# A change to a kernel

A Trainium2 kernel in raw Bass. Each change is traced through the code before it is run; then its result is given, and at the end why.

## The inputs

From the reference program:

~~~python
D_MODEL = 1024
BATCH = 1
SEQ = 256
DEPTH = 1
D_MIX = D_MODEL
D_CONV = D_MIX // 2
CONV_GROUPS = 8
CONV_GROUP_DIM = D_CONV // CONV_GROUPS
CONV_WIDTH = 3
GDN_HEADS = 4
GDN_HEAD_DIM = (D_MIX - D_CONV) // GDN_HEADS
GDN_WIDTH = GDN_HEADS * GDN_HEAD_DIM
GDN_CONV_WIDTH = 4
GDN_CHUNK = 64
D_FF = 2816
NORM_EPS = 1e-6
D_IN_PROJ = 3 * D_CONV + 4 * GDN_WIDTH + 2 * GDN_HEADS
CONV_DIM = 1024
CONV_KERNEL = 31
N_HEADS = 8
QK_NOPE_DIM = 128
QK_ROPE_DIM = 64
V_HEAD_DIM = 128
Q_LORA_RANK = 384
KV_LORA_RANK = 256
ROPE_THETA = 10000.0
Q_BLOCK = 128
D_FF_2 = 4 * D_MODEL
N_BRANCHES = 2
EPS = 1e-6
IN_WIDTHS = (2 * CONV_DIM, Q_LORA_RANK, KV_LORA_RANK, QK_ROPE_DIM, N_BRANCHES * D_MODEL)
IN_DIM = sum(IN_WIDTHS)
IN_SPLIT = tuple(int(v) for v in np.cumsum(IN_WIDTHS)[:-1])
_drawn_inputs = setup_inputs
def setup_inputs(seed=0):
    out = dict(first_inputs(seed))
    for name, value in second_inputs(seed + 1).items():
        if name != "x":
            out[name + "_2"] = value
    return out
def setup_inputs(seed=0):
    import zlib
    import numpy as np
    out = dict(_drawn_inputs(seed))
    spreads = {}
    factors = {'gdn_A_log': 3.783,
     'gdn_dt_bias': 8.0,
     'gdn_out_norm': 3.848,
     'ffn2_norm': 3.378,
     'b_ada_2': 3.886,
     'g_pre_mix_2': 7.503,
     'g_post_mix_2': 8.0,
     'g_pre_mlp_2': 8.0,
     'g_post_mlp_2': 8.0,
     'conv_b_2': 52.902,
     'conv_norm_g_2': 7.974,
     'conv_norm_b_2': 64.0,
     'q_norm_g_2': 8.0,
     'kv_norm_g_2': 8.0}
    for name, (base, spread) in spreads.items():
        noise = np.random.default_rng([zlib.crc32(name.encode()), seed]).standard_normal(out[name].shape)
        drawn = base * np.exp(spread * noise) if base else spread * noise
        out[name] = __import__('jax').numpy.asarray(drawn.astype(out[name].dtype))
    for name, factor in factors.items():
        out[name] = (out[name] * factor).astype(out[name].dtype)
    return out
~~~

## The kernel

This version passes the check below. Parts that the changes do not touch are left out, as marked.

~~~python
from contextlib import ExitStack
import numpy as np
import concourse.bass as bass
from concourse import mybir
F32 = mybir.dt.float32
F32R = mybir.dt.float32r
BF16 = mybir.dt.bfloat16
I32 = mybir.dt.int32
ACT = mybir.ActivationFunctionType
ALU = mybir.AluOpType
AX_X = mybir.AxisListType.X
P = 128
T = 256
D = 1024
KT = D // P
# ... lines 16 to 29 left out
ROPE = 64
# ... lines 31 to 114 left out
def slab_plan():
# ... lines 116 to 123 left out
    plan.extend([("mix_out", n) for n in range(4)])
# ... lines 125 to 136 left out
SEQUENCES = {
    "x_high": (("n1_xh", 8), ("n2_xh", 8), ("mo_xh", 4), ("n3_xh", 8), ("h_xh", 8), ("c_xh", 8), ("h2_xh", 8)),
    "x_low": (("n1_xl", 8), ("n2_xl", 8), ("mo_xl", 4), ("n3_xl", 8), ("h_xl", 8), ("c_xl", 8), ("h2_xl", 8)),
# ... lines 140 to 164 left out
FIRST = {}
# ... lines 166 to 201 left out
def two_blocks(nc, a):
    with ExitStack() as ctx:
# ... lines 204 to 211 left out
        resid = sb("resid", [P, KT, T])
        xh = sb("xh", [P, KT, T], F32R)
        xl = sb("xl", [P, KT, T], F32R)
# ... lines 215 to 239 left out
        ps = [ctx.enter_context(nc.psum_tensor(f"ps{i}", [P, 512], F32)) for i in range(8)]
# ... lines 241 to 250 left out
        def pair(ap):
            return ap.rearrange("p (m t) -> p m t", m=2)
# ... lines 253 to 270 left out
        cb = tiles(w_cb, 4)
# ... lines 272 to 319 left out
        def S(name):
            name = SHARED.get(name, (name, 0))[0]
            if name not in named:
                named[name] = sem("s_" + name)
            return named[name]
        def at(name, count):
            return S(name), count + SHARED.get(name, (name, 0))[1]
# ... lines 327 to 329 left out
        taken = sem("taken")
# ... lines 331 to 340 left out
        def _(sp):
# ... lines 342 to 347 left out
            def wide(s, slot_of, w, c0):
                free(s)
                sp.dma_start(slot(slot_of, KT), rows[w][:, :, bass.ds(c0, 256)]).then_inc(slot_loaded[slot_of % SLOTS], 16)
# ... lines 351 to 357 left out
            def ffn(name, w_in, w_out, start):
                s0 = FIRST[name + "_gate"]
                wide(s0, s0, w_in, 0)
                wide(s0 + 1, s0 + 1, w_in, D_FF)
                modulation(0 if name == "ffn1" else FF_STEPS - 1 + ADA_MIX)
                for k in range(1, start):
                    s = s0 + 3 * k - 1
                    wide(s, s, w_in, 256 * k)
                    wide(s + 1, s + 1, w_in, D_FF + 256 * k)
                    deep(s + 2, s + 2, w_out, k - 1)
                with sp.Fori(0, FF_STEPS - start) as i:
                    s = s0 + 3 * start - 1
                    wide(s + i * 3, s, w_in, i * 256 + 256 * start)
                    wide(s + 1 + i * 3, s + 1, w_in, i * 256 + (D_FF + 256 * start))
# ... lines 372 to 377 left out
            for n, c0 in enumerate(MIX_COL):
# ... lines 379 to 385 left out
                else:
                    wide(s, s, "w_mix_in", c0)
# ... lines 388 to 390 left out
            for n in range(4):
                wide(FIRST["mix_out"] + n, FIRST["mix_out"] + n, "w_mix_out", 256 * n)
# ... lines 393 to 397 left out
            for s in range(FIRST["glu"], FIRST["mlp_in"]):
                phase, n = PLAN[s]
                if phase == "glu":
                    wide(s, s, "w_in_2", 1024 * (n % 2) + 256 * (n // 2))
                elif phase in column:
                    w, c0 = column[phase]
                    wide(s, s, w, c0 + 256 * n)
                elif phase == "lat" and n < 2:
                    wide(s, s, "w_in_2", gq + 256 * n)
# ... lines 407 to 426 left out
            wide(s0, s0, "w_mlp_in_2", 0)
            with sp.Fori(0, (MLP_STEPS - 1) // SLOTS) as i:
                for r in range(SLOTS):
                    s = s0 + 1 + 2 * r
                    wide(s + i * 6, s, "w_mlp_in_2", i * 768 + 256 * (r + 1))
# ... lines 432 to 439 left out
        def _(pool):
# ... lines 441 to 457 left out
            def squares(n, ready, dst):
                for b in range(4):
                    pool.wait_ge(*at(ready, b + 1))
                    pool.tensor_tensor(dst[:, 2 * b:2 * b + 2, :], resid[:, 2 * b:2 * b + 2, :], resid[:, 2 * b:2 * b + 2, :],
# ... lines 462 to 471 left out
            pool.wait_ge(*at("mix_evac", 13))
# ... lines 473 to 485 left out
            pool.tensor_tensor(cc[:, :, :], cc[:, :, :], cb[:, :, :], ALU.mult).then_inc(S("short_y"), 1)
# ... lines 487 to 542 left out
            for name, tag in (("y", "x3_last"), ("z", "x4_last")):
# ... lines 544 to 546 left out
                pool.tensor_tensor(resid[:, 6:8, :], resid[:, 6:8, :], qn[:, 6:8, :], ALU.add).then_inc(S(tag), 1)
        @block.scalar
        def _(act):
            st = Steps(act, s_astep)
            def cast(s):
                act.wait_ge(slot_loaded[s % SLOTS], landed(s))
                if s >= SLOTS:
                    act.wait_ge(taken, s - SLOTS + 1)
                n = slab_floats(s)
                act.activation(wh[:, s % SLOTS, 0:n], raw[:, s % SLOTS, 0:n], ACT.Copy).then_inc(high_done, 1)
            def cast_in_loop(s, i, per, count):
                act.wait_ge(slot_loaded[s % SLOTS], i * (16 * count) + landed(s))
                act.wait_ge(taken, i * per + (s - SLOTS + 1))
                act.activation(wh[:, s % SLOTS, :], raw[:, s % SLOTS, :], ACT.Copy).then_inc(high_done, 1)
            def norm_in(n, ready, gain):
                for t in range(KT):
                    if t % 2 == 0:
                        act.wait_ge(*at(ready, t // 2 + 1))
                    act.activation(xh[:, t, :], resid[:, t, :], ACT.Copy, scale=col(gain, t)).then_inc(S(n + "_xh"), 1)
# ... lines 566 to 568 left out
            def ffn(name):
# ... lines 570 to 573 left out
                def round_hidden(count):
                    act.wait_ge(*at(name + "_h", count))
                    act.activation(fh[:, :, :], pair(hid[:, 3, :]), ACT.Copy).then_inc(S(name + "_fh"), 1)
# ... lines 577 to 584 left out
                with act.Fori(0, FF_STEPS - 1) as i:
# ... lines 586 to 589 left out
                    act.wait_ge(taken, i * 3 + (s + 3))
# ... lines 591 to 643 left out
            st(act.activation(a_log[:, 0:1], a_log[:, 0:1], ACT.Exp))
            act.activation(small[0:4, 2, :], small[0:4, 1, :], ACT.Exp).then_inc(S("ab_exp"), 1)
            act.wait_ge(*at("ab_one", 1))
            act.activation(small[0:4, 4, :], small[0:4, 3, :], ACT.Ln).then_inc(S("ab_ln"), 1)
            act.activation(beta_row[0:4, :], small[0:4, 5, :], ACT.Sigmoid).then_inc(S("beta"), 1)
            cast(s0 + 7 + 3)
            cast(s0 + 8 + 3)
            for n in range(2):
                act.wait_ge(*at("g_spread", n + 1))
                act.activation(g_row[:, 2 * n:2 * n + 2, :], pair(ps[n][:, :]), ACT.Copy).then_inc(S("g_row"), 1)
            cast(s0 + 9 + 3)
            act.wait_ge(*at("dt_diff", 1))
            act.activation(dt_mat, dt_mat, ACT.Exp).then_inc(S("dt_exp"), 1)
            act.activation(cols[:, 16:20], cols[:, 4:8], ACT.Exp).then_inc(S("g_exp"), 1)
            act.activation(cols[:, 20:24], cols[:, 24:28], ACT.Exp).then_inc(S("g_exp"), 1)
            act.activation(exp_g, g_row[:, :, CH:2 * CH], ACT.Exp).then_inc(S("g_exp"), 1)
            cast(s0 + 10 + 3)
            act.wait_ge(*at("v_turned", 2))
            for u in range(UNITS):
                act.activation(v_beta[:, u * P:(u + 1) * P], ps[2 + u // 4][:, (u % 4) * P:(u % 4 + 1) * P], ACT.Copy,
                               scale=cols[:, 8 + u:9 + u]).then_inc(S("v_nat"), 1)
            cast(s0 + 11 + 3)
            act.wait_ge(*at("cols_ready", 1))
            act.wait_ge(*at("at_done", 1))
            act.wait_ge(*at("k_turned", 2))
            for u in range(UNITS):
                dst = k_dec[:, u * P:(u + 1) * P] if u < 4 else k_be[:, (u - 4) * P:(u - 3) * P]
                scale = cols[:, 20 + u:21 + u] if u < 4 else cols[:, 28 + u - 4:29 + u - 4]
                act.activation(dst, ps[2 + u // 4][:, (u % 4) * P:(u % 4 + 1) * P], ACT.Copy, scale=scale)\
                    .then_inc(S("k_nat"), 1)
            cast(s0 + 12 + 3)
            with act.Fori(0, LEVELS) as i:
                act.wait_ge(*at("inv_x", i * 2 + 2))
                act.activation(x_mat[:, 512:1024], ps[1][:, :], ACT.Copy).then_inc(S("inv_xa"), 1)
            act.wait_ge(*at("w_mm", 1))
            act.activation(x_mat[:, 0:512], ps[1][:, :], ACT.Copy).then_inc(S("w_t"), 1)
            root("short", ps[6][0:8, 0:T], small[0:8, 6, :], 64)
            act.wait_ge(*at("s_mm", 1))
            act.activation(state, ps[2][:, :], ACT.Copy).then_inc(S("state"), 1)
            act.wait_ge(*at("o_mm", 1))
            act.activation(o_t[:, :, 0:CH], tiles(ps[3][:, :], 4), ACT.Copy).then_inc(S("o_t"), 1)
            cast(s0 + 13 + 3)
            act.wait_ge(*at("o_mm", 2))
            act.activation(o_t[:, :, CH:2 * CH], tiles(ps[2][:, :], 4), ACT.Copy).then_inc(S("o_t"), 1)
            act.wait_ge(*at("o_t", 2))
            act.activation(sq[:, 0:4, :], o_t[:, :, :], ACT.Square).then_inc(S("o_sq"), 1)
            cast(s0 + 14 + 3)
            root("o", ps[3][0:8, 0:T], small[0:8, 6, :], DH)
            for n in range(2):
                act.wait_ge(*at("mix_evac", 14 + n))
                act.activation(gz[:, 2 * n:2 * n + 2, :], gz[:, 2 * n:2 * n + 2, :], ACT.Silu).then_inc(S("gz_silu"), 1)
            for n in range(2):
                act.wait_ge(*at("short_out", n + 1))
                act.wait_ge(taken, FIRST["mix_out"])
                act.activation(xh[:, 2 * n:2 * n + 2, :], cb[:, 2 * n:2 * n + 2, :], ACT.Copy).then_inc(S("mo_xh"), 1)
            for n in range(2):
                act.wait_ge(*at("gdn_out", n + 1))
                act.activation(xh[:, 4 + 2 * n:6 + 2 * n, :], o_t[:, 2 * n:2 * n + 2, :], ACT.Copy).then_inc(S("mo_xh"), 1)
            for n in range(4):
                cast(FIRST["mix_out"] + n + 3)
            norm_in("n3", "mix_resid", "ffn2_norm")
            root("n3", ps[6][:, 0:T], std[:, :], D)
            ffn("ffn2")
            for t in range(KT):
                act.wait_ge(*at("ffn2_resid", t // 2 + 1))
                act.activation(qn[:, t, :], resid[:, t, :], ACT.Square, scale=col("final_norm", t)).then_inc(S("fg_sq"), 1)
            root("f", ps[6][:, 0:T], std[:, :], D)
            act.wait_ge(*at("m2", 1))
            act.activation(kr, kr_raw, ACT.Sqrt, scale=1.0 / D, bias=eps).then_inc(S("g_std"), 1)
            for t in range(KT):
                act.wait_ge(*at("h_f", t + 1))
                act.activation(xh[:, t, :], kn[:, t, :], ACT.Identity, bias=ada[:, t:t + 1]).then_inc(S("h_xh"), 1)
            for n in range(4):
                s = FIRST["glu"] + 2 * n
                cast(s + 3)
                act.wait_ge(taken, s + 2)
                if n:
                    act.wait_ge(*at("glu", n))
                act.activation(hid[:, 0, :], ps[5 + 2 * (n % 2)][:, :], ACT.Sigmoid).then_inc(S("glu_sig"), 1)
                cast(s + 4)
            act.wait_ge(*at("angles", 1))
            act.activation(sines, sines, ACT.Sin).then_inc(S("rope_tables"), 1)
            act.activation(cosines, cosines, ACT.Sin).then_inc(S("rope_tables"), 1)
            s = FIRST["lat"]
            for n in range(3):
                cast(s + n + 3)
                act.wait_ge(taken, s + n + 1)
                bank = ps[4 + n % 2]
                if n < 2:
                    act.activation(lat[:, 2 * n:2 * n + 2, :], pair(bank[:, :]), ACT.Copy).then_inc(S("lat"), 1)
                else:
                    act.activation(lat[:, 4, :], bank[:, 0:T], ACT.Copy).then_inc(S("lat"), 1)
                    act.activation(kr_raw, bank[:, T:2 * T], ACT.Copy).then_inc(S("lat"), 1)
            act.wait_ge(*at("lat", 4))
            act.activation(lat_sq, lat[:, :, :], ACT.Square).then_inc(S("lat_sq"), 1)
            def gate_logits(phase, n, bank):
                s = SLAB_OF[phase, n]
                cast(s + 3)
                act.wait_ge(taken, s + 1)
                act.activation(gate_mem[phase][:, 2 * n:2 * n + 2, :], pair(bank[:, :]), ACT.Copy).then_inc(S("logits"), 1)
            gate_logits("gate_b", 0, ps[5])
# ... lines 745 to 747 left out
            for t in range(5):
                act.wait_ge(*at("lat_n", 1))
                gain = col("q_norm_g_2", t) if t < 3 else col("kv_norm_g_2", t - 3)
                act.activation(yh[:, t, :], lat[:, t, :], ACT.Copy, scale=gain).then_inc(S("lat_yh"), 1)
            gate_logits("gate_b", 1, ps[4])
            gate_logits("gate_b", 2, ps[5])
            for n in range(3):
                s = FIRST["uq"] + n
                cast(s + 3)
                act.wait_ge(taken, s + 1)
                dst = qn[:, 4 * n:4 * n + 4, :] if n < 2 else qr_raw[:, :, :]
                for b in range(2):
                    act.activation(dst[:, 2 * b:2 * b + 2, :], pair(ps[2 * n + b][:, :]), ACT.Copy).then_inc(S("q"), 1)
            s = FIRST["ukv"]
            cast(s + 3)
            act.wait_ge(taken, s + 1)
            for b, bank in enumerate(KEY_BANKS):
                act.activation(kn[:, 2 * b:2 * b + 2, :], pair(ps[bank][:, :]), ACT.Copy).then_inc(S("k"), 1)
            cast(s + 4)
            act.wait_ge(taken, s + 2)
            act.wait_ge(*at("lat_yl", 5))
            for b, bank in enumerate(VALUE_BANKS):
                act.activation(v[:, b // 2, (b % 2) * 512:(b % 2 + 1) * 512], ps[bank][:, :], ACT.Copy).then_inc(S("v"), 1)
# ... lines 771 to 780 left out
            def attn_scale(h):
                c = 8 * (h % 2)
                act.wait_ge(*at("att_inv", h + 1))
                st(act.activation(prob[h % 2][:, 0:P], prob[h % 2][:, 0:P], ACT.Copy, scale=att_col[:, c + 6:c + 7]))
                act.activation(prob[h % 2][:, P:3 * P], prob[h % 2][:, P:3 * P], ACT.Copy, scale=att_col[:, c + 7:c + 8])\
                    .then_inc(S("att_norm"), 1)
            def attn_probs(h):
                act.wait_ge(*at("att_turned", h + 1))
                act.activation(prob_t[h % 2], ps[2 + h % 2][:, 0:3 * P], ACT.Copy).then_inc(S("att_pt"), 1)
            def attn_out(h):
                act.wait_ge(*at("att_o", h + 1))
                if h == 0:
                    act.wait_ge(taken, FIRST["ukv"] + 2)
                act.activation(yh[:, h, :], ps[4 + h % 2][:, 0:T], ACT.Copy).then_inc(S("o_yh"), 1)
# ... lines 795 to 817 left out
            for t in range(KT):
# ... lines 819 to 822 left out
                act.activation(xh[:, t, :], conv[:, t, :], ACT.Copy).then_inc(S("c_xh"), 1)
# ... lines 824 to 826 left out
            for n in range(4):
                cast(FIRST["conv_out"] + n + 3)
                act.wait_ge(*at("mixed", n + 1))
                act.activation(yh[:, 2 * n:2 * n + 2, :], kn[:, 2 * n:2 * n + 2, :], ACT.Copy).then_inc(S("w_yh"), 1)
            for n in range(4):
                s = FIRST["w_out"] + n
                act.wait_ge(taken, s + 1)
                act.activation(conv[:, 2 * n:2 * n + 2, :], pair(ps[4 + n % 2][:, :]), ACT.Copy).then_inc(S("y"), 1)
# ... lines 835 to 839 left out
            for b in range(4):
                act.wait_ge(*(at("x3", b + 1) if b < 3 else at("x3_last", 1)))
                act.activation(v_sq[:, 2 * b:2 * b + 2, :], resid[:, 2 * b:2 * b + 2, :], ACT.Square).then_inc(S("x3_sq"), 1)
            root("x3", ps[7][:, 0:T], std[:, :], D)
            cast(FIRST["w_out"] + 3 + 3)
            for t in range(KT):
                act.wait_ge(*at("h2_f", t + 1))
                act.activation(xh[:, t, :], qn[:, t, :], ACT.Identity, bias=ada[:, 24 + t:25 + t]).then_inc(S("h2_xh"), 1)
            s0 = FIRST["mlp_in"]
            def square(count):
                act.wait_ge(*at("mlp_relu", count))
                act.activation(fh[:, :, :], pair(hid[:, 0, :]), ACT.Square).then_inc(S("mlp_fh"), 1)
            cast(s0 + 3)
            square(1)
            with act.Fori(0, (MLP_STEPS - 1) // SLOTS - 1) as i:
                for r in range(SLOTS):
                    s = s0 + 1 + 2 * r
                    cast_in_loop(s + 3, i, 6, 2)
                    act.wait_ge(taken, i * 6 + (s + 2))
                    square(i * 3 + (r + 2))
                    cast_in_loop(s + 4, i, 6, 2)
            for k in range(MLP_STEPS - SLOTS, MLP_STEPS):
# ... lines 862 to 864 left out
                act.wait_ge(taken, s + 2)
# ... lines 866 to 868 left out
            for n in range(4):
                act.wait_ge(*at("z_bank", n + 1))
                act.activation(v_sq[:, 2 * n:2 * n + 2, :], pair(ps[n][:, :]), ACT.Square).then_inc(S("z_sq"), 1)
            root("z", ps[6][:, 0:T], std[:, :], D)
            for n, (half, tk) in enumerate(OUT_ORDER):
                act.wait_ge(*at("turned", n + 1))
                act.activation(upad_out[:, tk, half * 512:(half + 1) * 512], ps[4 + n % 2 + 2 * (n // 2)][:, :], ACT.Copy)\
                    .then_inc(S("out_ready"), 1)
        @block.vector
        def _(dve):
# ... lines 879 to 888 left out
            def norm_in(n, gain):
                for t in range(KT):
                    dve.wait_ge(*at(n + "_xh", t + 1))
                    dve.scalar_tensor_tensor(xl[:, t, :], resid[:, t, :], col(gain, t), xh[:, t, :].bitcast(F32),
# ... lines 893 to 897 left out
            def scaled(dst, bank, r=rstd):
                return dve.tensor_tensor(dst, pair(bank[:, :]), spread(r[:, :], 2), ALU.mult)
            def ffn(name, n):
                s0 = FIRST[name + "_gate"]
                def gate(s, count):
                    dve.wait_ge(taken, s + 1)
                    scaled(pair(hid[:, 0, :]), ps[4]).then_inc(S(name + "_gate"), 1)
                def up(s, count):
                    dve.wait_ge(taken, s + 1)
                    scaled(pair(hid[:, 2, :]), ps[5]).then_inc(S(name + "_up"), 1)
# ... lines 908 to 911 left out
                def rest(count):
                    dve.wait_ge(*at(name + "_fh", count))
                    dve.tensor_tensor(fl[:, :, :], pair(hid[:, 3, :]), fh[:, :, :].bitcast(F32), ALU.subtract)\
# ... lines 915 to 937 left out
                dve.wait_ge(taken, s + 1)
                for b in range(4):
                    dve.scalar_tensor_tensor(resid[:, 2 * b:2 * b + 2, :], pair(ps[b][:, :]), 0.5,
                                             resid[:, 2 * b:2 * b + 2, :], ALU.mult, ALU.add).then_inc(S(name + "_resid"), 1)
# ... lines 942 to 944 left out
            for b in range(4):
                dve.tensor_copy(resid[:, 2 * b:2 * b + 2, :], pair(ps[4 + b][:, :])).then_inc(S("x_in"), 1)
# ... lines 947 to 963 left out
            def evac(n, dst):
                dve.wait_ge(taken, s0 + n + 1)
                scaled(dst, ps[4 + n % 2]).then_inc(S("mix_evac"), 1)
                dve.wait_ge(*at("mix_evac", n + 1))
# ... lines 968 to 982 left out
            dve.wait_ge(taken, s0 + MIX_AB + 1)
# ... lines 984 to 987 left out
            dve.tensor_scalar(small[0:4, 0, :], small[0:4, 0, :], a_log[:, 1:2], None, ALU.add).then_inc(S("mix_evac"), 1)
            dve.wait_ge(*at("mix_evac", MIX_AB + 1))
# ... lines 990 to 1019 left out
            for b in range(4):
                dve.tensor_tensor(qkv[:, 2 * b:2 * b + 2, :], qkv[:, 2 * b:2 * b + 2, :], pair(ps[b][:, :]), ALU.mult)\
# ... lines 1022 to 1024 left out
            for b in range(2):
                dve.wait_ge(*at("b_spread", b + 1))
                dve.tensor_tensor(kb[:, 2 * b:2 * b + 2, :], k_n[:, 2 * b:2 * b + 2, :], pair(ps[2 + b][:, :]), ALU.mult)\
# ... lines 1028 to 1060 left out
            evac(11, cb[:, 0:2, :])
# ... lines 1062 to 1075 left out
                for b in range(2):
                    for n, m in enumerate((t_mat, tt_mat)):
                        dve.wait_ge(*at("inv_y", i * 4 + (2 * b + n + 1)))
                        dve.tensor_tensor(m[:, b * 512:(b + 1) * 512], m[:, b * 512:(b + 1) * 512], ps[2 + b + 2 * n][:, :],
                                          ALU.subtract).then_inc(S("inv_t"), 1)
            between_halves(con[:, C["levels"]:C["levels"] + P])
            evac(12, cb[:, 2:4, :])
            sub(s0 + 12 + 3)
            with dve.Fori(0, LEVELS - 1) as i:
                level(i)
            level(LEVELS - 1, last=True)
            dve.wait_ge(*at("v_mm", 1))
            dve.tensor_copy(v_new[:, 0:512], ps[0][:, :]).then_inc(S("v_new"), 1)
            inverse("short", small[0:8, 7, :], small[0:8, 6, :])
            evac(13, gz[:, 0:2, :])
            dve.wait_ge(*at("v_mm", 2))
            dve.tensor_copy(v_new[:, 512:1024], ps[1][:, :]).then_inc(S("v_new"), 1)
            sub(s0 + 13 + 3)
            for b in range(2):
                dve.wait_ge(*at("short_spread", b + 1))
                bank = ps[(6, 0)[b]]
                for t in (2 * b, 2 * b + 1):
                    ins = dve.scalar_tensor_tensor(cb[:, t, :], cc[:, t, :], col("conv_out_norm", t),
                                                   bank[:, (t % 2) * T:(t % 2 + 1) * T], ALU.mult, ALU.mult)
                ins.then_inc(S("short_out"), 1)
            evac(14, gz[:, 2:4, :])
            sub(s0 + 14 + 3)
            for b in range(2):
                dve.wait_ge(*at("mo_xh", b + 1))
                dve.tensor_tensor(xl[:, 2 * b:2 * b + 2, :], cb[:, 2 * b:2 * b + 2, :], xh[:, 2 * b:2 * b + 2, :].bitcast(F32),
                                  ALU.subtract).then_inc(S("mo_xl"), 1)
            inverse("o", small[0:8, 7, :], small[0:8, 6, :])
            dve.wait_ge(*at("gz_silu", 2))
            for b in range(2):
                dve.wait_ge(*at("o_spread", b + 1))
                st(dve.scalar_tensor_tensor(o_t[:, 2 * b:2 * b + 2, :], o_t[:, 2 * b:2 * b + 2, :], col("gdn_out_norm", 0),
                                            pair(ps[b][:, :]), ALU.mult, ALU.mult))
                st.sync()
                dve.tensor_tensor(o_t[:, 2 * b:2 * b + 2, :], o_t[:, 2 * b:2 * b + 2, :], gz[:, 2 * b:2 * b + 2, :], ALU.mult)\
                    .then_inc(S("gdn_out"), 1)
            for b in range(2):
                dve.wait_ge(*at("mo_xh", b + 3))
                dve.tensor_tensor(xl[:, 4 + 2 * b:6 + 2 * b, :], o_t[:, 2 * b:2 * b + 2, :],
                                  xh[:, 4 + 2 * b:6 + 2 * b, :].bitcast(F32), ALU.subtract).then_inc(S("mo_xl"), 1)
# ... lines 1120 to 1126 stand in the diff
            norm_in("n3", "ffn2_norm")
            ffn("ffn2", "n3")
            dve.wait_ge(*at("ffn2_resid", 4))
            for t in range(KT):
                dve.wait_ge(*at("ffn2_resid", t // 2 + 1))
                dve.wait_ge(*at("fg_sq", t + 1))
                if t % 2 == 0:
                    dve.wait_ge(*at("f_sq", t // 2 + 1))
                dve.tensor_scalar(resid[:, t, :], resid[:, t, :], col("final_norm", t), None, ALU.mult).then_inc(S("x2_scaled"), 1)
            dve.wait_ge(*at("ada_taken", ADA_STEPS))
            g, r = VECS["b_ada_2"]
            st(dve.tensor_tensor(ada[:, :], ps[7][:, 0:ADA_TILES], vec[:, g * P + r:g * P + r + ADA_TILES], ALU.add))
            st.sync()
            def vecs(name):
                g, r = VECS[name]
                return vec[:, g * P + r:g * P + r + KT]
            dve.scalar_tensor_tensor(mods[:, 0, :], ada[:, 8:16], 1.0, vecs("g_pre_mix_2"), ALU.add, ALU.mult)
            dve.tensor_tensor(mods[:, 1, :], ada[:, 16:24], vecs("g_post_mix_2"), ALU.mult)
            dve.scalar_tensor_tensor(mods[:, 2, :], ada[:, 32:40], 1.0, vecs("g_pre_mlp_2"), ALU.add, ALU.mult)
            st(dve.tensor_tensor(mods[:, 3, :], ada[:, 40:48], vecs("g_post_mlp_2"), ALU.mult))
            st.sync()
            inverse("f", rstd[:, :], std[:, :])
            dve.wait_ge(*at("f_stat", 2))
            st(dve.tensor_tensor(kr_raw, ps[5][:, 0:T], rstd[:, :], ALU.mult))
            st.sync()
            dve.tensor_tensor(kr_raw, kr_raw, rstd[:, :], ALU.mult).then_inc(S("m2"), 1)
            inverse("g", hid[:, 0, 0:T], kr)
            st(dve.tensor_tensor(hid[:, 0, 0:T], hid[:, 0, 0:T], rstd[:, :], ALU.mult))
            st.sync()
            dve.wait_ge(*at("x2_scaled", KT))
            for n in range(KT + 2):
                if n < KT:
                    dve.scalar_tensor_tensor(kn[:, n, :], resid[:, n, :], mods[:, 0, n:n + 1], hid[:, 0, 0:T], ALU.mult,
                                             ALU.mult).then_inc(S("h_f"), 1)
                t = n - 2
                if t < 0:
                    continue
                dve.wait_ge(*at("h_xh", t + 1))
                dve.scalar_tensor_tensor(xl[:, t, :], kn[:, t, :], ada[:, t:t + 1], xh[:, t, :].bitcast(F32), ALU.add,
                                         ALU.subtract).then_inc(S("h_xl"), 1)
            st(dve.tensor_tensor(resid[:, :, :], resid[:, :, :], spread(rstd[:, :], KT), ALU.mult))
            dve.wait_ge(*at("upads", 1))
            taps_left = [(group, k) for group in DVE_TILES for k in range(TAPS)]
# ... lines 1170 to 1181 left out
            for n in range(4):
# ... lines 1183 to 1185 left out
                dve.tensor_tensor(upad[:, 2 * n:2 * n + 2, PAD:PAD + T], pair(ps[4 + 2 * (n % 2)][:, :]), pair(hid[:, 0, :]),
# ... lines 1187 to 1224 left out
            for b in range(2):
                dve.wait_ge(*at("q_swap", b + 1))
                st(dve.tensor_tensor(pair(hid[:, 2 + b, :]), pair(ps[2 + b][:, :]), spread(sines, 2), ALU.mult))
# ... lines 1228 to 1275 left out
            def mix_b(n):
                dve.wait_ge(taken, FIRST["attn_out"] + n + 1)
                dve.wait_ge(*at("gates", 2))
                dve.tensor_tensor(kn[:, 2 * n:2 * n + 2, :], pair(ps[4 + n % 2][:, :]), gate_mem["gate_b"][:, 2 * n:2 * n + 2, :],
# ... lines 1280 to 1291 left out
            for t in range(KT):
                dve.wait_ge(*at("c_xh", t + 1))
                dve.tensor_tensor(xl[:, t, :], conv[:, t, :], xh[:, t, :].bitcast(F32), ALU.subtract).then_inc(S("c_xl"), 1)
# ... lines 1295 to 1303 left out
            for n in range(4):
                s = FIRST["conv_out"] + n
                dve.wait_ge(taken, s + 1)
                st(dve.tensor_tensor(pair(hid[:, n, :]), pair(ps[4 + n % 2][:, :]), gate_mem["gate_a"][:, 2 * n:2 * n + 2, :],
# ... lines 1308 to 1310 left out
                dve.tensor_tensor(kn[:, 2 * n:2 * n + 2, :], kn[:, 2 * n:2 * n + 2, :], pair(hid[:, n, :]), ALU.add)\
# ... lines 1312 to 1323 left out
            def add_normed(tag, done):
                dve.wait_ge(*at(done, 4))
                for b in range(3):
# ... lines 1327 to 1329 left out
                    dve.tensor_tensor(resid[:, both, :], resid[:, both, :], qn[:, both, :], ALU.add).then_inc(S(tag), 1)
# ... lines 1331 to 1338 left out
            for n in range(KT + 2):
                if n < KT:
                    dve.scalar_tensor_tensor(qn[:, n, :], resid[:, n, :], mods[:, 2, n:n + 1], rstd[:, :], ALU.mult, ALU.mult)\
                        .then_inc(S("h2_f"), 1)
                t = n - 2
                if t < 0:
                    continue
                dve.wait_ge(*at("h2_xh", t + 1))
                dve.scalar_tensor_tensor(xl[:, t, :], qn[:, t, :], ada[:, 24 + t:25 + t], xh[:, t, :].bitcast(F32), ALU.add,
                                         ALU.subtract).then_inc(S("h2_xl"), 1)
            sub(FIRST["w_out"] + 3 + 3)
            s0 = FIRST["mlp_in"]
            def relu(s):
                dve.wait_ge(taken, s + 1)
                dve.tensor_scalar(hid[:, 0, :], ps[4][:, :], 0.0, None, ALU.max).then_inc(S("mlp_relu"), 1)
            def rest(count):
                dve.wait_ge(*at("mlp_relu", count))
                dve.tensor_tensor(hid[:, 1, :], hid[:, 0, :], hid[:, 0, :], ALU.mult).then_inc(S("mlp_sq"), 1)
                dve.wait_ge(*at("mlp_sq", count))
                dve.wait_ge(*at("mlp_fh", count))
                dve.tensor_tensor(fl[:, :, :], pair(hid[:, 1, :]), fh[:, :, :].bitcast(F32), ALU.subtract)\
                    .then_inc(S("mlp_fl"), 1)
            relu(s0)
            sub(s0 + 3)
            rest(1)
            with dve.Fori(0, (MLP_STEPS - 1) // SLOTS - 1) as i:
                for r in range(SLOTS):
                    s = s0 + 1 + 2 * r
                    relu(i * 6 + s)
                    sub_in_loop(s + 3, i, 6)
                    rest(i * 3 + (r + 2))
                    sub_in_loop(s + 4, i, 6)
            for k in range(MLP_STEPS - SLOTS, MLP_STEPS):
                s = s0 + 2 * k - 1
                relu(s)
                if s + 3 < N_SLABS:
                    sub(s + 3)
                rest(k + 1)
                if s + 4 < N_SLABS:
                    sub(s + 4)
            for n in range(4):
                dve.wait_ge(*at("z_sq", n + 1))
                gained(n, lambda t: ps[t // 2][:, (t % 2) * T:(t % 2 + 1) * T], 3, "z_gained")
            inverse("z", rstd[:, :], std[:, :])
# ... lines 1383 to 1402 stand in the diff
                h, l = (w[:, slab % SLOTS, :].rearrange("p (k m) -> p k m", k=2) for w in (wh, wl))
                for k in range(2):
                    for m in range(KT):
                        for w, r in ((h, fh), (h, fl), (l, fh)):
                            mm = pe.matmul(ps[m // 2][:, (m % 2) * T:(m % 2 + 1) * T], w[:, k, m * P:(m + 1) * P], r[:, k, :],
                                           start=False, stop=False, skip_group_check=True)
                mm.then_inc(taken, 1)
            def clear_sums():
                for b in range(4):
                    pe.matmul(ps[b][:, :], zero[0:1, 0:P], zero[0:1, :], start=True, stop=True, skip_group_check=True)
            def column_sums(n, src, k_tiles, out, ready, signal=True, by_pair=False):
                pe.wait_ge(*at(*ready))
                for k in range(k_tiles):
                    if by_pair and k % 2 == 0 and k:
                        pe.wait_ge(*at(ready[0], ready[1] + k // 2))
                    mm = pe.matmul(out, ones, src(k), start=(k == 0), stop=(k == k_tiles - 1), skip_group_check=True)
                if signal:
                    mm.then_inc(S(n + "_stat"), 1)
            def one(k):
                return k + 1
            def modulate(step):
                pe.wait_ge(*at("ada_free", step + 1))
                for m in range(2):
                    mm = pe.matmul(ps[7][:, bass.ds(step * 2 + m, 1)], ada_sum[:, m * P:(m + 1) * P], ones[:, 0:1], start=True,
                                   stop=True, skip_group_check=True)
                mm.then_inc(S("ada_taken"), 1)
            def ffn(name, n, prev_free):
                s0 = FIRST[name + "_gate"]
                column_sums(n, lambda k: sq[:, k, :], KT, ps[6][:, 0:T], (n + "_sq", 1), by_pair=True)
                wide(s0, ps[4], xh, xl, n + "_xl", one)
                if name == "ffn1":
                    pe.wait_ge(*at("vec_loaded", 16 * (N_VEC - 1)))
                    for g in range(4):
                        rows_g = STAGE_ROWS[g]
                        mm = pe.transpose(ps[1][:, g * P:g * P + rows_g], stage[0:rows_g, g, :], ident[0:rows_g, 0:rows_g])
                    mm.then_inc(S("vec_turned"), 1)
                if prev_free:
                    pe.wait_ge(*at(*prev_free))
                wide(s0 + 1, ps[5], xh, xl)
                if name == "ffn1":
                    pe.wait_ge(*at("vec", 2))
                clear_sums()
                with pe.Fori(0, FF_STEPS - 1) as i:
                    s = s0 + 2
                    pe.wait_ge(*at(name + "_gate", i + 1))
                    wide(i * 3 + s, ps[4], xh, xl, slab=s)
                    pe.wait_ge(*at(name + "_up", i + 1))
                    wide(i * 3 + (s + 1), ps[5], xh, xl, slab=s + 1)
                    pe.wait_ge(*at(name + "_fl", i + 1))
                    deep(i * 3 + (s + 2), slab=s + 2)
# ... lines 1453 to 1471 left out
            def mix(n, **kw):
                if n >= 2:
                    pe.wait_ge(*at("mix_evac", n - 1))
                wide(s0 + n, ps[4 + n % 2], xh, xl, m_tiles=1 if n == MIX_AB else 2, **kw)
# ... lines 1476 to 1478 left out
            mix(0, tile_ready="n2_xl", tile_base=one)
            for n in range(1, 6):
                mix(n)
            def row_sums(n, name, tile_of, count, bank, ready):
                pe.wait_ge(*at(*ready))
                sel = const(name, 8 * count).rearrange("p (t r) -> p t r", r=8)
                for t in range(count):
                    mm = pe.matmul(bank[0:8, 0:T], sel[:, t, :], sq[:, tile_of + t, :], start=(t == 0), stop=(t == count - 1),
# ... lines 1487 to 1500 left out
            def four_units(bank, name, half, lhs, rhs):
                for u in range(4 * half, 4 * half + 4):
                    mm = pe.matmul(unit(bank, u % 4), lhs(u), rhs(u), start=(u % 4 == 0), stop=True, skip_group_check=True)
# ... lines 1504 to 1537 left out
            pe.wait_ge(*at("v_nat", 8))
            turn_units("k_turned", k_n)
            mix(12)
            pe.wait_ge(*at("mix_evac", 13))
            pe.wait_ge(*at("at_done", 1))
            pe.wait_ge(*at("k_nat", 8))
            with pe.Fori(0, LEVELS) as i:
                pe.wait_ge(*at("inv_b", i + 1))
                pe.wait_ge(*at("inv_t", i * 4 + 1))
                four_units(ps[0], "inv_x", 0, lambda u: unit(b_mat, u), lambda u: unit(t_mat, u))
                pe.wait_ge(*at("inv_t", i * 4 + 3))
                four_units(ps[1], "inv_x", 1, lambda u: unit(b_mat, u), lambda u: unit(t_mat, u))
                pe.wait_ge(*at("inv_xv", i + 1))
                four_units(ps[2], "inv_y", 0, lambda u: unit(tt_mat, u), lambda u: unit(x_mat, u))
                four_units(ps[4], "inv_y", 0, lambda u: unit(x_mat, u), lambda u: unit(tt_mat, u))
                pe.wait_ge(*at("inv_t", i * 4 + 4))
                pe.wait_ge(*at("inv_xa", i + 1))
                four_units(ps[3], "inv_y", 1, lambda u: unit(tt_mat, u), lambda u: unit(x_mat, u))
                four_units(ps[5], "inv_y", 1, lambda u: unit(x_mat, u), lambda u: unit(tt_mat, u))
            pe.wait_ge(*at("inv_t", 4 * LEVELS + 2))
            four_units(ps[0], "v_mm", 0, lambda u: unit(tt_mat, u), lambda u: unit(v_beta, u))
            pe.wait_ge(*at("inv_t", 4 * LEVELS + 4))
            for h in range(HEADS):
                mm = pe.matmul(unit(ps[1], h), unit(k_be, h), unit(tt_mat, HEADS + h), start=(h == 0), stop=True,
                               skip_group_check=True)
            mm.then_inc(S("w_mm"), 1)
            row_sums("short", "grp_row_of", 4, 4, ps[6], ("short_sq", 1))
            mix(13)
            pe.wait_ge(*at("v_new", 1))
            four_units(ps[2], "s_mm", 0, lambda u: unit(k_dec, u), lambda u: unit(v_new, u))
            four_units(ps[3], "o_mm", 0, lambda u: unit(v_new, u), lambda u: unit(at_mat, u))
            pe.wait_ge(*at("short_rstd", 1))
            spread_rows("short_spread", "grp_sel", small[0:8, 7, :], 4, 8, (6, 0))
            pe.wait_ge(*at("w_t", 1))
            pe.wait_ge(*at("state", 1))
            for h in range(HEADS):
                pe.matmul(unit(ps[1], h), unit(tt_mat, HEADS + h), unit(v_beta, HEADS + h), start=(h == 0), stop=False,
                          skip_group_check=True)
                mm = pe.matmul(unit(ps[1], h), unit(x_mat, h), unit(state, h), start=False, stop=True, skip_group_check=True)
            mm.then_inc(S("v_mm"), 1)
            mix(14)
            pe.wait_ge(*at("v_new", 2))
            for h in range(HEADS):
                pe.matmul(unit(ps[2], h), unit(state, h), q_n[:, h, CH:2 * CH], start=(h == 0), stop=False, skip_group_check=True)
# ... lines 1582 to 1596 stand in the diff
            column_sums("f", lambda k: qn[:, k, :], KT, ps[5][:, 0:T], ("fg_sq", 8))
            for n in range(4):
                s = FIRST["glu"] + 2 * n
                if n >= 2:
                    pe.wait_ge(*at("glu", n - 1))
                wide(s, ps[4 + 2 * (n % 2)], xh, xl, "h_xl" if n == 0 else None, one)
                wide(s + 1, ps[5 + 2 * (n % 2)], xh, xl)
            s = FIRST["lat"]
            pe.wait_ge(*at("glu", 3))
            for n in range(3):
                if n == 2:
                    pe.wait_ge(*at("lat", 1))
                wide(s + n, ps[4 + n % 2], xh, xl)
            pe.wait_ge(*at("lat", 2))
            wide(SLAB_OF["gate_b", 0], ps[5], xh, xl)
            pe.wait_ge(*at("glu", 4))
            pe.wait_ge(*at("lat_sq", 1))
            for k in range(3):
                pe.matmul(ps[6][:, 0:T], ones, lat_sq[:, k, :], start=(k == 0), stop=(k == 2), skip_group_check=True)
            for k in range(2):
                mm = pe.matmul(ps[6][:, T:2 * T], ones, lat_sq[:, 3 + k, :], start=(k == 0), stop=(k == 1), skip_group_check=True)
            mm.then_inc(S("lat_stat"), 1)
            pe.wait_ge(*at("lat", 4))
            swap = const("swap", P)
            pe.matmul(ps[7][:, 0:T], swap, kr_raw, start=True, stop=True).then_inc(S("kr_swap"), 1)
            wide(SLAB_OF["gate_b", 1], ps[4], xh, xl)
            pe.wait_ge(*at("logits", 1))
            wide(SLAB_OF["gate_b", 2], ps[5], xh, xl)
            for n in range(3):
                s = FIRST["uq"] + n
                pe.wait_ge(low_done, s + 1)
                if n == 2:
                    pe.wait_ge(*at("logits", 3))
                h, l = (w[:, s % SLOTS, 0:1536].rearrange("p (k m) -> p k m", k=3) for w in (wh, wl))
                for m in range(4):
                    for k in range(3):
                        if n == 0 and m == 0:
                            pe.wait_ge(*at("lat_yl", k + 1))
                        for j, (w, r) in enumerate(((h, yh), (h, yl), (l, yh))):
                            mm = pe.matmul(ps[2 * n + m // 2][:, (m % 2) * T:(m % 2 + 1) * T], w[:, k, m * P:(m + 1) * P],
                                           r[:, k, :], start=(m % 2 == 0 and k == 0 and j == 0), stop=(k == 2 and j == 2),
                                           skip_group_check=True)
                mm.then_inc(taken, 1)
            s = FIRST["ukv"]
# ... lines 1641 to 1651 left out
            mm.then_inc(taken, 1)
            pe.wait_ge(*at("q", 6))
            for b in range(2):
                pe.matmul(pair(ps[2 + b][:, :]), swap, qr_raw[:, 2 * b:2 * b + 2, :], start=True, stop=True).then_inc(S("q_swap"), 1)
            pe.wait_ge(low_done, s + 2)
            h, l = (w[:, (s + 1) % SLOTS, :].rearrange("p (k m) -> p k m", k=2) for w in (wh, wl))
            for b, bank in enumerate(VALUE_BANKS):
# ... lines 1659 to 1661 left out
                for k in range(2):
                    for j, (w, r) in enumerate(((h, yh), (h, yl), (l, yh))):
                        mm = pe.matmul(ps[bank][:, :], r[:, 3 + k, tk * P:(tk + 1) * P], w[:, k, half * 512:(half + 1) * 512],
                                       start=(k == 0 and j == 0), stop=(k == 1 and j == 2), skip_group_check=True)
            mm.then_inc(taken, 1)
            def scores(h):
                if h >= 2:
                    pe.wait_ge(*at("att_max", h - 1))
                bank, off = ps[h % 2], ROPE * (h % 2)
                for qt in range(2):
                    out = bank[:, qt * P:qt * P + (qt + 1) * P]
# ... lines 1673 to 1684 left out
            def weigh(h):
# ... lines 1686 to 1688 left out
                bank = ps[4 + h % 2]
                pe.matmul(bank[:, 0:T], v[:, 0, h * P:(h + 1) * P], prob_t[h % 2][:, 0:T], start=True, stop=False,
                          skip_group_check=True)
                pe.matmul(bank[:, P:T], v[:, 1, h * P:(h + 1) * P], prob_t[h % 2][:, T:T + P], start=False, stop=True,
                          skip_group_check=True).then_inc(S("att_o"), 1)
            pe.wait_ge(*at("k", 4))
            wide(SLAB_OF["gate_b", 3], ps[7], xh, xl)
# ... lines 1696 to 1698 left out
            for h in range(NH + 2):
                if h + 1 < NH:
                    scores(h + 1)
                if h in GATE_AT_HEAD:
# ... lines 1703 to 1705 left out
                    wide(SLAB_OF[GATE_AT_HEAD[h]], ps[6 + GATE_AT_HEAD[h][1] % 2], xh, xl)
# ... lines 1707 to 1716 left out
            def four(phase, x, y, freed, first=None, base=one, start_free=None, between=None):
                for n in range(4):
# ... lines 1719 to 1722 left out
                    wide(FIRST[phase] + n, ps[4 + n % 2], x, y, first if n == 0 else None, base)
# ... lines 1724 to 1730 left out
            four("conv_out", xh, xl, "mixed", "c_xl", one, start_free=(("mixed_b", 3), ("mixed_b", 4)))
# ... lines 1732 to 1745 left out
            wide(s0, ps[4], xh, xl, "h2_xl", one)
            with pe.Fori(0, (MLP_STEPS - 1) // SLOTS) as i:
                for r in range(SLOTS):
                    s = s0 + 1 + 2 * r
                    pe.wait_ge(*at("mlp_relu", i * 3 + (r + 1)))
                    wide(i * 6 + s, ps[4], xh, xl, slab=s)
                    pe.wait_ge(*at("mlp_fl", i * 3 + (r + 1)))
                    deep(i * 6 + (s + 1), slab=s + 1)
# ... lines 1754 to 1764 left out
            for n, (half, tk) in enumerate(OUT_ORDER):
                for t in range(4 * half, 4 * half + 4):
                    pe.wait_ge(*(at("x4", t // 2 + 1) if t < 6 else at("x4_last", 1)))
                    mm = pe.transpose(ps[4 + n % 2 + 2 * (n // 2)][:, (t % 4) * P:(t % 4 + 1) * P],
                                      resid[:, t, tk * P:(tk + 1) * P], ident)
# ... lines 1770 to 1775 left out
def kernel(**inputs):
# ... lines 1777 to 1779 left out
    arrays = {f"in_{n}": np.ascontiguousarray(inputs[n]) for n in _INS}
# ... lines 1781 to 1786 left out
~~~

## The check

Each version is built for the chip and then run in the instruction-level simulator with its race detector on. The run must end, and the outputs must be finite and agree with the reference within bounds. A version can fail by a data race, a semaphore race, a deadlock, NaN or inf, wrong values, a read of memory that it has not written, or a refusal by the build. The simulator fills memory that was never written with NaN and refuses most reads of bytes that still belong to an earlier tile. The race detector takes semaphore waits and drains, with what follows from them, as order. Queue order serves between TensorE's matmuls and transposes, except in the row-tile case below; on another engine it does not order a compute instruction's write after an earlier compute instruction's read, whatever the distance. It also counts as data races, when nothing orders them, two engines on one PSUM bank and 32-partition quadrant, reads included; two matmuls from different row tiles of one tiling mode into one bank and quadrant; and two Pool instructions in which different Q7 cores both read or both write the same 16 partitions, the cores being counted from each operand's start partition. A wait on an engine's compute instruction covers its earlier compute instructions. Most reads of SBUF or PSUM bytes last written under another tensor's name are refused, padding included.

## Change 1, to the kernel above

~~~diff
--- before.py
+++ after.py
@@ -1120,7 +1120,7 @@
             for n in range(4):
                 s = FIRST["mix_out"] + n
                 dve.wait_ge(taken, s + 1)
-                dve.tensor_tensor(resid[:, 2 * n:2 * n + 2, :], pair(ps[4 + n % 2][:, :]), resid[:, 2 * n:2 * n + 2, :],
+                dve.tensor_tensor(resid[:, 2 * n:2 * n + 2, :], pair(ps[5 - n % 2][:, :]), resid[:, 2 * n:2 * n + 2, :],
                                   ALU.add).then_inc(S("mix_resid"), 1)
                 sub(s + 3)
             dve.wait_ge(*at("mix_resid", 4))
@@ -1383,20 +1383,21 @@
             add_normed("x4", "z_gained")
         @block.tensor
         def _(pe):
-            def wide(s, bank, x, y, tile_ready=None, tile_base=0, slab=None, m_tiles=2):
+            def wide(s, bank, x, y, tile_ready=None, tile_base=0, slab=None, m_tiles=2, inputs=range(KT)):
                 slab = s if slab is None else slab
                 pe.wait_ge(low_done, s + 1)
                 n = KT * P * m_tiles
                 h, l = (w[:, slab % SLOTS, 0:n].rearrange("p (k m) -> p k m", k=KT) for w in (wh, wl))
                 for m in range(m_tiles):
-                    for k in range(KT):
+                    for k in inputs:
                         if tile_ready is not None and m == 0:
                             pe.wait_ge(*at(tile_ready, tile_base(k)))
                         for j, (w, r) in enumerate(((h, x), (h, y), (l, x))):
                             mm = pe.matmul(bank[:, m * T:(m + 1) * T], w[:, k, m * P:(m + 1) * P], r[:, k, :],
                                            start=(m == 0 and k == 0 and j == 0), stop=(k == KT - 1 and j == 2),
                                            skip_group_check=True)
-                mm.then_inc(taken, 1)
+                if inputs[-1] == KT - 1:
+                    mm.then_inc(taken, 1)
             def deep(s, slab=None):
                 slab = s if slab is None else slab
                 pe.wait_ge(low_done, s + 1)
@@ -1582,15 +1583,19 @@
                 mm = pe.matmul(unit(ps[2], h), unit(v_new, HEADS + h), unit(at_mat, HEADS + h), start=False, stop=True,
                                skip_group_check=True)
             mm.then_inc(S("o_mm"), 1)
+            s_out = FIRST["mix_out"]
+            wide(s_out, ps[5], xh, xl, "mo_xl", lambda k: k // 2 + 1, inputs=range(KT // 2))
             row_sums("o", "row_of", 0, 4, ps[3], ("o_sq", 1))
+            pe.wait_ge(*at("mix_evac", 15))
+            wide(s_out + 1, ps[4], xh, xl, inputs=range(KT // 2))
             pe.wait_ge(*at("o_rstd", 1))
             pe.wait_ge(*at("short_out", 2))
             spread_rows("o_spread", "row_sel", small[0:8, 7, :], 4, 8, (0, 1))
-            pe.wait_ge(*at("mix_evac", 15))
             for n in range(4):
                 if n >= 2:
                     pe.wait_ge(*at("mix_resid", n - 1))
-                wide(FIRST["mix_out"] + n, ps[4 + n % 2], xh, xl, "mo_xl" if n == 0 else None, lambda k: k // 2 + 1)
+                wide(s_out + n, ps[5 - n % 2], xh, xl, "mo_xl" if n == 0 else None, lambda k: k // 2 + 1,
+                     inputs=range(KT // 2 if n < 2 else 0, KT))
             pe.wait_ge(*at("mix_resid", 3))
             ffn("ffn2", "n3", ("mix_resid", 4))
             column_sums("f", lambda k: kn[:, k, :], KT, ps[6][:, 0:T], ("f_sq", 1), by_pair=True)
~~~

### Trace

**Step 1. The hunks in order.**
- DVE residual add: reads `ps[5 - n % 2]` in place of `ps[4 + n % 2]`, so the banks are 5, 4, 5, 4. It touches `resid`, `taken` and `mix_resid`.
- `wide`: gains `inputs=range(KT)`. The k loop runs over it, and `taken` is incremented only when the last k is 7.
- PE after `o_mm` 2: the k = 0..3 half of slab `s_out` goes into `ps[5]`, waiting on `mo_xl`. Then come `row_sums("o")` into `ps[3]`, the moved wait on `mix_evac` 15, and the k = 0..3 half of `s_out + 1` into `ps[4]`.
- Final loop: n = 0, 1 do k = 4..7 and n = 2, 3 do all k, into `ps[5 - n % 2]`.

**Step 2. Do the start flags survive the split?**
For n = 0, the first half has `start` true at m=0, k=0, j=0 only. By the Trainium skill's page on PSUM, that clears the bits of the whole bank in the quadrants written. The m=1 columns are then clear, so their k=0 matmul overwrites and k=1..3 add. The second half begins at k=4 with `start` false, so it adds in both column halves.

Between the halves PE writes `ps[3]`, `ps[4]` and, in `spread_rows(..., (0, 1))`, banks 0 and 1. For n = 1 in `ps[4]`, only banks 0, 1 and 5 are written between. No printed matmul clears either partial sum. The arithmetic matches that of a whole `wide`.

**Step 3. Does `taken` keep its count?**
The first halves end at k=3, so `if inputs[-1] == KT - 1` is false and nothing is incremented. The second halves give one each, for `s_out` and then `s_out + 1`. All default calls end at 7 and still increment. ACT's `cast(s)` refills a slot only after `taken` reaches `s - SLOTS + 1`, so the two slabs stay in place between their halves.

**Step 4. Is `ps[5]` free when the first half of `s_out` starts?**
Bank 5 was last filled by `mix(13)` and is read by `evac(13, gz[:, 0:2, :])`. `mix(14)` waits only for `mix_evac` 13, which is `evac(12)`, so it does not cover this. The first matmul, however, waits on `mo_xl` with `k // 2 + 1` = 1. On DVE that increment stands after `evac(13)` and `evac(14)`, and each `evac` ends with its own wait, `dve.wait_ge(*at("mix_evac", n + 1))`. So `mo_xl` 1 implies `mix_evac` 15, and both banks have been read. There is no race on bank 5 or 4.

That protection comes from a wait on a late value. The question is what `mo_xl` 1 itself needs.

**Step 5. Who produces `mo_xl` 1, and from what?**
DVE: `dve.wait_ge(*at("mo_xh", b + 1))`, then the subtraction into `xl[:, 0:2, :]` with `.then_inc(S("mo_xl"), 1)`. So it needs `mo_xh` 1.

`SEQUENCES` puts `mo_xl` after `n1_xl` 8 and `n2_xl` 8 in one shared count. If the elided `SHARED` adds those as the base, the wait is for 17, and the seventeenth increment is exactly this one. The sixteen earlier increments cannot satisfy it.

`mo_xh` 1 comes from ACT. The printed order there is:
- `act.activation(sq[:, 0:4, :], ..., ACT.Square).then_inc(S("o_sq"), 1)`
- `cast(s0 + 14 + 3)`
- `root("o", ps[3][0:8, 0:T], small[0:8, 6, :], DH)`
- two `gz` Silu activations, waiting for `mix_evac` 14 and 15
- `short_out` wait, `taken` wait, then the activation with `S("mo_xh")`

So ACT must get through `root("o", ...)` before it issues `mo_xh` 1.

**Step 6. Does `root("o")` need something that PE now does later?**
It takes the square root of `ps[3][0:8, 0:T]`. The writer is `row_sums("o", "row_of", 0, 4, ps[3], ("o_sq", 1))`. The body of `root` and the end of `row_sums` are left out, so the semaphore's name is not printed. The data dependency is: ACT reads PSUM written by TensorE on another instruction stream. The architecture page of the Trainium skill says that engines synchronize only through semaphores. ACT's last printed wait on PE before this is `o_mm` 2 (and `taken` `s0 + 15` in the cast, met by `mix(14)`). Neither covers `row_sums("o")`, which itself waits for ACT's `o_sq`. A version that passes the race detector must therefore have the wait inside `root`, in line with the `n + "_stat"` increment printed in `column_sums`.

In the old order PE ran `row_sums("o")` directly after `o_mm` 2, needing only `o_sq` 1. In the new order it stands behind `wide(s_out, ps[5], xh, xl, "mo_xl", ...)`.

**Step 7. Running the queues by hand.**
- PE: `o_mm` 2 is signalled. Next it waits `low_done >= s_out + 1`, met by `sub(s0 + 12 + 3)`, since the `mix_out` slabs begin at `s0 + 15`. Then it waits for `mo_xl` 1.
- ACT: `o_t` 2 and `o_sq` 1 are done and the cast is done. It stops in `root("o")` for the row sums.
- DVE: `short_out` 1 and 2, `evac(14)` and `sub(s0 + 14 + 3)` are done. It stops at `mo_xh` 1.
- Pool and SP: neither writes PSUM nor has a printed increment of `mo_xh` or `mo_xl`.

The cycle is PE → `mo_xl` 1 → DVE → `mo_xh` 1 → ACT → sums in `ps[3]` → PE. Every queue issues in program order, so no timing avoids it.

**Step 8. Could TensorE reach `row_sums` early?**
The tensor engine page allows only LDWEIGHTS to be pulled ahead, while matmuls stay in program order. The blocked `pe.wait_ge` precedes all of the row sums' instructions. The cycle stands.

**Step 9. The remaining places.**
DVE at n reads `ps[5 - n % 2]` and PE fills the same bank, so the indices agree. For n = 2, PE waits for `mix_resid` 1, the reader of bank 5; for n = 3, `mix_resid` 2, the reader of bank 4.

Then `pe.wait_ge(*at("mix_resid", 3))` precedes `ffn2`, whose first `wide` writes `ps[4]`, now read by add 4. That `wide` waits for `n3_xl` 1, which DVE issues after `dve.wait_ge(*at("mix_resid", 4))`, so the bank is covered. `ps[5]` is guarded by `prev_free`, also `mix_resid` 4.

The new calls use the same operand kinds and add no allocation, so no build rule is touched.

**Step 10. Weighing.**
Sums, slots and banks hold up. The one fault is the placement of the `mo_xl` wait ahead of the o row sums, which ACT needs before it can produce `mo_xh`. It is met on every schedule, before any output exists. The wait within `root` is an unseen link, and the data dependency requires it. The forecast is a deadlock.

Verdict before the run: it deadlocks (chance of passing: 3 in 100).

### Result

The version deadlocked.

~~~text
DeadlockException: Deadlock detected!
simulate(): machine quiescent with 51 timeline(s) still parked — deadlock:
  core 0 I-1162: parked on SemWait { wait: SyncWait { sync_type: semaphore, id: 141, ant_name: Some("s_sums"), wait_mode: sem_ge_imm, wait_value: Some(5), wait_reg: None }, receive_overhead_ns: 8 }
  core 0 I-162: parked on SemWait { wait: SyncWait { sync_type: semaphore, id: 104, ant_name: Some("low_done"), wait_mode: sem_ge_imm, wait_value: Some(52), wait_reg: None }, receive_overhead_ns: 0 }
  core 0 I-2165: parked on SemWait { wait: SyncWait { sync_type: semaphore, id: 140, ant_name: Some("s_x_high"), wait_mode: sem_ge_imm, wait_value: Some(17), wait_reg: None }, receive_overhead_ns: 7 }
  core 0 I-4311: parked on SemWait { wait: SyncWait { sync_type: semaphore, id: 214, ant_name: Some("s_x_low"), wait_mode: sem_ge_imm, wait_value: Some(17), wait_reg: None }, receive_overhead_ns: 29 }
[cut]
~~~

## Trying a fix

Step 7's cycle: `s_x_low` 17 is `mo_xl` 1 on PE, `s_x_high` 17 is `mo_xh` 1 on DVE, and `s_sums` 5 is likely `root("o")` on ACT. The message is cut. PE must issue `row_sums("o")` before its first `mo_xl` wait.

~~~diff
--- before.py
+++ after.py
@@ -1585,6 +1585,6 @@
             mm.then_inc(S("o_mm"), 1)
             s_out = FIRST["mix_out"]
+            row_sums("o", "row_of", 0, 4, ps[3], ("o_sq", 1))
             wide(s_out, ps[5], xh, xl, "mo_xl", lambda k: k // 2 + 1, inputs=range(KT // 2))
-            row_sums("o", "row_of", 0, 4, ps[3], ("o_sq", 1))
             pe.wait_ge(*at("mix_evac", 15))
             wide(s_out + 1, ps[4], xh, xl, inputs=range(KT // 2))
~~~

`row_sums("o")` needs only `o_sq` 1, so ACT can leave `root("o")` and issue `mo_xh` 1 and 2. DVE issues `mo_xl` 1 and 2 before `inverse("o")`, so both first halves can run before `o_rstd`. `mo_xl` 1 still follows `evac(13)` and `evac(14)`, which free banks 5 and 4. No count changes and both halves stay split. The remaining risk is a clear of a partial sum in left-out code, which looks small because `spread_rows` is given banks 0 and 1. Chance of passing: 93 in 100.

The patched version passed the check.

The run confirms that issuing `row_sums("o")` first breaks the ring; the patched version was not run on a chip. This cures the fault and keeps both first halves. It gives up work placed before the row sums, and `mo_xh` 1 still stands behind `root("o")`, so the halves cannot cover that root. The Scalar queue's order is the other place to mend. That `s_sums` belongs to `root` is a guess at left-out lines.

## Why change 1 failed

The deciding rule comes from the architecture and tensor engine pages of the Trainium skill: engines synchronize only through semaphores, and matmuls stay in program order. Before the change `row_sums("o")` directly followed the matmuls that signal `o_mm` 2 and needed only `o_sq` 1, so the Scalar engine's order was harmless. A chip would hang too (not run).

The trace in hindsight. Steps 5 to 7 decided it, and they hold. Step 5 left open the base of 16, with `SHARED` left out; the 17 on both semaphores settles it. Step 6 inferred the wait inside the unprinted `root`; the parked wait on `s_sums` 5 likely is that wait. The pass of the patched version agrees with steps 2, 3, 4 and 9 on start flags, `taken`, and banks 4 and 5, in the simulator only.

To carry over. When work with a semaphore wait is moved ahead of other work on one engine's queue, follow that wait back through each engine's program order and check that no producer on the way first needs the work now standing behind it.
